# A change to a kernel

A Trainium2 kernel in Tile. Each change is traced through the code before it is run; then its result is given, and at the end why.

## The inputs

From the reference program:

~~~python
D_MODEL = 1024
BATCH = 1
SEQ = 512
DEPTH = 2
GRID_W = 64
CTX_LEN = 256
D_MIX = D_MODEL
D_RWKV = D_MIX // 4
RWKV_HEAD_DIM = 64
RWKV_HEADS = D_RWKV // RWKV_HEAD_DIM
DECAY_LORA = 64
ICL_LORA = 64
D_CONV = D_MIX // 4
CONV_WIDTH = 3
D_ATTN = D_MIX // 2
DIFF_HEAD_DIM = 64
DIFF_V_DIM = 2 * DIFF_HEAD_DIM
DIFF_HEADS = D_ATTN // DIFF_V_DIM
Q_BLOCK = 128
ROPE_THETA = 10000.0
ROPE_AXIS_DIM = DIFF_HEAD_DIM // 2
NORM_EPS = 1e-6
RWKV_GN_EPS = 64e-5
IN_SPLITS = (D_RWKV, D_RWKV, D_RWKV, DECAY_LORA, DECAY_LORA, ICL_LORA, ICL_LORA, D_RWKV,
             D_CONV, D_CONV, D_CONV, D_CONV,
             D_ATTN, D_ATTN, D_ATTN, D_ATTN)
D_IN = 4 * D_RWKV + 2 * DECAY_LORA + 2 * ICL_LORA + 4 * D_CONV + 4 * D_ATTN
CHUNK = 64
N_LEFT_CHUNKS = 8
BAND = (N_LEFT_CHUNKS + 1) * CHUNK
HEAD_DIM = 64
N_HEADS_A = 8
N_HEADS_B = 8
A_W = N_HEADS_A * HEAD_DIM
B_W = N_HEADS_B * HEAD_DIM
MIX_W = A_W + B_W
REL_CLIP = 256
LRU_WIDTH = D_MODEL
LRU_BLOCKS = 4
CONV_WIDTH_2 = 4
def setup_inputs(seed=0):
    out = dict(first_inputs(seed))
    for name, value in second_inputs(seed + 1).items():
        if name != "x":
            out[name + "_2"] = value
    return out
def setup_inputs(seed=0):
    import zlib
    import numpy as np
    out = dict(_drawn_inputs(seed))
    spreads = {}
    factors = {'rwkv_w_up': 5.761,
     'rwkv_ln_g': 3.906,
     'rwkv_ln_b': 30.235,
     'diff_subln_g': 2.734,
     'rg_b_a_2': 58.555,
     'rg_b_i_2': 27.394}
    for name, (base, spread) in spreads.items():
        noise = np.random.default_rng([zlib.crc32(name.encode()), seed]).standard_normal(out[name].shape)
        drawn = base * np.exp(spread * noise) if base else spread * noise
        out[name] = __import__('jax').numpy.asarray(drawn.astype(out[name].dtype))
    for name, factor in factors.items():
        out[name] = (out[name] * factor).astype(out[name].dtype)
    return out
~~~

## The kernel

This version passes the check below. Parts that the changes do not touch are left out, as marked.

~~~python
import math
from contextlib import ExitStack
import numpy as np
import concourse.bass as bass
import concourse.tile as tile
from concourse import mybir
F32 = mybir.dt.float32
F32R = mybir.dt.float32r
AF = mybir.ActivationFunctionType
ALU = mybir.AluOpType
AX = mybir.AxisListType
PSUM = bass.MemoryType.PSUM
DRAM = bass.MemoryType.DRAM
P = 128
D = 1024
KC = 8
TL = 512
TC = 256
T = TL + TC
DEPTH = 2
DFF = 2816
NF = DFF // P
EPS = 1e-6
GN_EPS = 64e-5
def _cols(v):
    v = np.asarray(v, np.float32)
    return v.reshape(v.shape[:-1] + (v.shape[-1] // P, P))
class Pack:
    def __init__(self):
        self.parts, self.off, self.n = [], {}, 0
    def add(self, name, arr):
        arr = np.ascontiguousarray(np.asarray(arr, np.float32))
        assert arr.shape[0] == P and arr.ndim == 2, (name, arr.shape)
        self.off[name] = (self.n, arr.shape[1])
        self.parts.append(arr)
        self.n += arr.shape[1]
    def array(self):
        return np.ascontiguousarray(np.concatenate(self.parts, axis=1))
def rope_tables():
    rows = TL // 64
    row = np.repeat(np.arange(rows, dtype=np.float32), 64)
    col = np.tile(np.arange(64, dtype=np.float32), rows)
# ... lines 43 to 53 left out
def const_pack():
# ... lines 55 to 58 left out
    same = (i[:, None] // 64) == (i[None, :] // 64)
# ... lines 60 to 74 left out
    k.add("db", ((i % 64) // 16)[:, None] == np.arange(4)[None, :])
    tt = np.arange(512)
    k.add("rs0", np.broadcast_to((tt % 64 != 0).astype(np.float32), (P, 512)))
    k.add("rs1", np.broadcast_to((tt % 64 != 63).astype(np.float32), (P, 512)))
    even = (i < 64).astype(np.float32)[:, None]
    k.add("even", even)
    k.add("odd", 1.0 - even)
    cos, sin = rope_tables()
    k.add("cos", cos)
    k.add("sin", sin)
    return k
def param_pack(a):
    k = Pack()
# ... lines 88 to 107 left out
def _wt(w, nk=8):
    K, N = w.shape
    return np.ascontiguousarray(w.reshape(K // (P * nk), nk, P, N // P, P).transpose(3, 0, 2, 1, 4))
# ... lines 111 to 125 left out
    rb = np.pad(a["attn_rel_bias_2"][0], ((0, 0), (127, 127)), mode="edge")
# ... lines 127 to 139 left out
POFF = None
def _offsets():
    z = lambda *s: np.zeros(s, np.float32)
    dummy = dict(norm_pre_g=z(2, D), norm_post_g=z(2, D), mod_b=z(2, 3 * D), rwkv_w0=z(2, 2, 256), rwkv_a0=z(2, 2, 256),
                 rwkv_k_k=z(2, 256), rwkv_k_a=z(2, 256), rwkv_ln_g=z(2, 256), rwkv_ln_b=z(2, 256), rwkv_r_k=z(2, 4, 64),
                 conv_w=z(2, 3, 256), diff_subln_g=z(2, P), diff_lambda=z(2, 4, 64), norm_mix_pre_2=z(2, D),
                 norm_mix_post_2=z(2, D), norm_ffn_pre_2=z(2, D), norm_ffn_post_2=z(2, D), rg_conv_w_2=z(1, 4, 1, D),
                 rg_conv_b_2=z(1, D), rg_lambda_2=z(1, D), rg_b_a_2=z(1, 4, 256), rg_b_i_2=z(1, 4, 256))
    return param_pack(dummy).off, const_pack().off
class Kern:
    def __init__(self, es, tc, ins, out, dbg=None, upto=99):
        self.es, self.tc, self.nc = es, tc, tc.nc
        self.i, self.out, self.dbg_aps, self.upto = ins, out, dbg or {}, upto
        self.poff, self.coff = _offsets()
        self.uid = 0
        self.rb = 1
        self.nax = 3
    def dbg(self, name, ap):
        if name in self.dbg_aps:
            self.nc.sync.dma_start(out=self.dbg_aps[name], in_=ap)
    def pool(self, name, side=None, space=None, es=None):
        self.uid += 1
        kw = dict(name=f"{name}{self.uid}", bufs=1, reuse_waits="tile")
        if side is not None:
            kw["side"] = side
        if space is not None:
            kw["space"] = space
        return (es or self.es).enter_context(self.tc.tile_pool(**kw))
    def t(self, pool, shape, tag, bufs=1, dt=F32):
        self.uid += 1
        return pool.tile(list(shape), dt, tag=tag, name=f"{tag}_{self.uid}", bufs=bufs)
    def setup(self):
        nc = self.nc
        self.cp = self.pool("const")
        self.wp = self.pool("wts")
        n = sum(w for _, w in self.poff.values())
        self.par = self.t(self.cp, [P, n], "par")
        n = sum(w for _, w in self.coff.values())
        self.con = self.t(self.cp, [P, n], "con")
        self.cct = self.t(self.cp, [P, KC, 2], "cct")
        nc.sync.dma_start(out=self.cct, in_=self.i["cc"])
        nc.sync.dma_start(out=self.par, in_=self.i["params"])
    def pc(self, name, j=0, n=1):
        o, w = self.poff[name]
        return self.par[:, o + j:o + j + n]
    def c(self, name):
        o, w = self.coff[name]
        return self.con[:, o:o + w]
    def load_w(self, src, nk=8, ncol=P, gain=None, bufs=(3, 2)):
        nc = self.nc
        raw = self.t(self.wp, [P, nk, ncol], "wraw", bufs[0])
        nc.sync.dma_start(out=raw, in_=src)
        hi = self.t(self.wp, [P, nk, ncol], "whi", bufs[1], F32R)
        lo = self.t(self.wp, [P, nk, ncol], "wlo", bufs[1], F32R)
        nc.scalar.copy(out=hi, in_=raw)
        nc.vector.tensor_tensor(out=lo, in0=raw, in1=hi.bitcast(F32), op=ALU.subtract)
        return hi, lo
    def split(self, hi, lo, src):
        self.nc.scalar.copy(out=hi, in_=src)
        self.nc.vector.tensor_tensor(out=lo, in0=src, in1=hi.bitcast(F32), op=ALU.subtract)
    def gemm(self, ps, wl, mov, total=None):
        nc = self.nc
        tot = sum(nk for _, _, nk in wl)
        kc = 0
        for hi, lo, nk in wl:
            for k in range(nk):
                for (w, sel) in ((hi, 0), (hi, 1), (lo, 0)):
                    for pp, mv in zip(ps, mov):
                        nc.tensor.matmul(pp, lhsT=w[:, k, :], rhs=mv(kc)[sel], start=(kc == 0 and w is hi and sel == 0),
                                         stop=(kc == tot - 1 and w is lo))
                kc += 1
    def rsqrt(self, pool, v, eps, n, tag="rsq", bufs=1, mk=None):
        nc = self.nc
        mk = mk or (lambda s: self.t(pool, [P, n], tag + s, bufs))
        ve, y, tm = mk("v"), mk("y"), mk("t")
        nc.vector.tensor_scalar(out=ve, in0=v, scalar1=float(eps), scalar2=None, op0=ALU.add)
        nc.scalar.activation(y, ve, AF.Ln)
        nc.scalar.activation(y, y, AF.Exp, scale=-0.5)
        nc.vector.tensor_tensor(out=tm, in0=y, in1=y, op=ALU.mult)
        nc.vector.scalar_tensor_tensor(out=tm, in0=tm, scalar=-0.5, in1=ve, op0=ALU.mult, op1=ALU.mult)
        nc.vector.scalar_tensor_tensor(out=y, in0=tm, scalar=1.5, in1=y, op0=ALU.add, op1=ALU.mult)
        return y
    def rw_alloc(self, l, es):
        nc = self.nc
        rp = self.rp = self.pool("rw", es=es)
        R = self.R = {}
        for n in ("r", "k", "v", "m0", "m1", "ks"):
            R[n] = self.t(rp, [P, 2, T], n)
        R["lw"] = self.t(rp, [P, T], "lw")
        R["la"] = self.t(rp, [P, T], "la")
        R["wup"] = self.t(rp, [P, 2, 256], "wup")
        nc.sync.dma_start(out=R["wup"], in_=self.i["wup"][l])
        ev, od = self.c("even"), self.c("odd")
        q = R["coef"] = self.t(rp, [P, 24], "coef")
        nc.vector.tensor_scalar(out=q[:, 0:4], in0=self.pc(f"rwkv_w0{l}", 0, 4), scalar1=0.5, scalar2=None, op0=ALU.mult)
        nc.vector.tensor_scalar(out=q[:, 4:8], in0=self.pc(f"rwkv_a0{l}", 0, 4), scalar1=0.5, scalar2=None, op0=ALU.mult)
        kk, ka = self.pc(f"rwkv_k_k{l}", 0, 2), self.pc(f"rwkv_k_a{l}", 0, 2)
        nc.vector.tensor_scalar(out=q[:, 8:10], in0=kk, scalar1=od, scalar2=ev, op0=ALU.mult, op1=ALU.add)
        nc.vector.tensor_scalar(out=q[:, 10:12], in0=kk, scalar1=ev, scalar2=od, op0=ALU.mult, op1=ALU.add)
        nc.vector.tensor_scalar(out=q[:, 12:14], in0=ka, scalar1=0.5, scalar2=None, op0=ALU.mult)
        nc.vector.tensor_scalar(out=q[:, 14:16], in0=ka, scalar1=-0.5, scalar2=1.0, op0=ALU.mult, op1=ALU.add)
        hf = self.t(rp, [P, 4], "hf")
        nc.vector.tensor_scalar(out=hf[:, 0:1], in0=od, scalar1=-0.5, scalar2=None, op0=ALU.mult)
        nc.vector.tensor_scalar(out=hf[:, 1:2], in0=ev, scalar1=-0.5, scalar2=None, op0=ALU.mult)
        R["hf"] = hf
        for s0, m_oth, hcol in ((16, ev, 0), (20, od, 1)):
            for dst, src in ((s0, 12), (s0 + 2, 14)):
                nc.vector.tensor_scalar(out=q[:, dst:dst + 2], in0=q[:, src:src + 2], scalar1=m_oth, scalar2=hf[:, hcol:hcol + 1],
                                        op0=ALU.mult, op1=ALU.add)
        R["D"], R["DT"], R["X"] = [], [], []
        for i in range(self.rb):
            dd = self.t(rp, [P, 8, 64], f"D{i}")
            dt = self.t(rp, [P, 8, 64], f"DT{i}")
            xx = self.t(rp, [64, 2, 16, 16], f"X{i}")
            nc.gpsimd.memset(dd, 0.0)
            nc.gpsimd.memset(dt, 0.0)
            nc.gpsimd.memset(xx, 0.0)
            for j in range(16):
                nc.gpsimd.memset(xx[:, 0, j, j:j + 1], 1.0)
            R["D"].append(dd)
            R["DT"].append(dt)
            R["X"].append(xx)
        R["state"] = [None, None]
        R["n"] = 0
        R["ys"] = None
    def rw_keys(self, l):
        nc, R, rp = self.nc, self.R, self.rp
        q = R["coef"]
        for hp in range(2):
            for a, b in ((0, 512), (512, T)):
                n = b - a
                sq = self.t(rp, [P, 512], "tmp", 4)
                nc.scalar.activation(sq[:, :n], R["k"][:, hp, a:b], AF.Square, scale=self.pc(f"rwkv_k_k{l}", hp))
                ps = self.t(self.pa, [P, 512], "ax", self.nax)
                nc.tensor.matmul(ps[:, :n], lhsT=self.c("bd"), rhs=sq[:, :n], start=True, stop=True)
                ss = self.t(rp, [P, 512], "tmp", 4)
                nc.vector.tensor_scalar(out=ss[:, :n], in0=ps[:, :n], scalar1=1e-24, scalar2=None, op0=ALU.max)
                nc.scalar.activation(ss[:, :n], ss[:, :n], AF.Ln)
                for j in (0, 1):
                    rn = self.t(rp, [P, 512], "tmp", 4)
                    nc.scalar.activation(rn[:, :n], ss[:, :n], AF.Exp, scale=R["hf"][:, j:j + 1])
                    nc.vector.scalar_tensor_tensor(out=R[f"m{j}"][:, hp, a:b], in0=R["k"][:, hp, a:b],
                                                   scalar=q[:, 8 + 2 * j + hp:9 + 2 * j + hp], in1=rn[:, :n], op0=ALU.mult, op1=ALU.mult)
    def rw_vt(self, tb):
        nc, R, rp = self.nc, self.R, self.rp
        ident = self.c("ident")
        ps = self.t(self.pa, [P, 8, 64], "ax", self.nax)
        vt = self.t(rp, [P, 8, 64], "vt", self.rb)
        for c in range(4):
            for hp in range(2):
                for e in range(2):
                    h = slice(e * 64, e * 64 + 64)
                    nc.tensor.matmul(ps[h, c * 2 + hp, :], lhsT=R["v"][h, hp, tb * 256 + c * 64:tb * 256 + c * 64 + 64], rhs=ident[h, h],
                                     start=True, stop=True)
        nc.scalar.copy(out=vt, in_=ps)
        return vt
    def rw_stage(self, l, d, st, with_y):
        nc, R, rp, pa = self.nc, self.R, self.rp, self.pa
        q = R["coef"]
        tb = st if (d == 0 or st == 0) else 3 - st
        sl = slice(tb * 256, tb * 256 + 256)
        dh = slice(d * 64, d * 64 + 64)
        par = R["n"] % self.rb
        if with_y and R["ys"] is None:
            R["ys"] = self.t(rp, [P, 2, T], "k")
        R["n"] += 1
        tmp = lambda: self.t(rp, [P, 512], "tmp", 4)
        v3 = lambda ap: ap.rearrange("p (a b) -> p a b", a=2)
        outs = []
        for j, src in ((0, "lw"), (1, "la")):
            ps = self.t(pa, [P, 512], "ax", self.nax)
            th = tmp()
            for hp in range(2):
                nc.tensor.matmul(ps[:, hp * 256:hp * 256 + 256], lhsT=R["wup"][dh, j, hp * 128:hp * 128 + 128], rhs=R[src][dh, sl],
                                 start=True, stop=True)
                nc.scalar.activation(th[:, hp * 256:hp * 256 + 256], ps[:, hp * 256:hp * 256 + 256], AF.Tanh, scale=0.5,
                                     bias=q[:, 4 * j + 2 * d + hp:4 * j + 2 * d + hp + 1])
            outs.append(th)
        th, ta = outs
        nc.vector.tensor_scalar(out=th, in0=th, scalar1=1.0, scalar2=-0.5 * math.exp(-0.5), op0=ALU.add, op1=ALU.mult)
        cum = tmp()
        rv = slice(None) if d == 0 else slice(None, None, -1)
        nc.vector.tensor_tensor_scan(out=cum[:, rv], data0=self.c(f"rs{d}")[:, rv], data1=th[:, rv], initial=0.0, op0=ALU.mult, op1=ALU.add)
        pp = self.t(rp, [P, 8, 65], "pp", self.rb)
        pi = self.t(rp, [P, 8, 64], "pi", self.rb)
        cu = cum.rearrange("p (a b) -> p a b", b=64)
        if d == 0:
            pc, pv, edge, last = pp[:, :, 1:65], pp[:, :, 0:64], pp[:, :, 0:1], pp[:, :, 64:65]
        else:
            pc, pv, edge, last = pp[:, :, 0:64], pp[:, :, 1:65], pp[:, :, 64:65], pp[:, :, 0:1]
        nc.gpsimd.memset(edge, 1.0)
        nc.scalar.activation(pc, cu, AF.Exp)
        nc.scalar.activation(pi, cu, AF.Exp, scale=-1.0)
        plast = self.t(rp, [P, 8], "plast", 2)
        nc.vector.tensor_copy(out=plast, in_=last.rearrange("p a b -> p (a b)"))
        G = self.t(rp, [P, 8, 2, 64], "G", self.rb)
        AR = self.t(rp, [P, 8, 2, 64], "AR", self.rb)
        first = (d == 0) if st == 0 else (st == 1)
        for j in range(2):
            f = tmp()
            for hp in range(2):
                nc.vector.tensor_scalar(out=f[:, hp * 256:hp * 256 + 256], in0=ta[:, hp * 256:hp * 256 + 256],
                                        scalar1=q[:, 16 + 4 * j + hp:17 + 4 * j + hp], scalar2=q[:, 18 + 4 * j + hp:19 + 4 * j + hp],
                                        op0=ALU.mult, op1=ALU.add)
            nc.vector.tensor_tensor(out=v3(f), in0=v3(f), in1=R[f"m{j}"][:, :, sl], op=ALU.mult)
            nc.vector.tensor_tensor(out=G[:, :, j, :], in0=f.rearrange("p (a b) -> p a b", b=64), in1=pi, op=ALU.mult)
            if with_y:
                h = slice(0, 64) if j == 0 else slice(64, 128)
                if first:
                    nc.scalar.copy(out=R["ks"][h, :, sl], in_=v3(f)[h])
                else:
                    nc.vector.tensor_tensor(out=R["ks"][h, :, sl], in0=R["ks"][h, :, sl], in1=v3(f)[h], op=ALU.add)
        m4 = lambda n, h: R[n][h, :, sl].rearrange("p a (c s) -> p a c s", s=64)
        p4 = lambda ap: ap.rearrange("p (a c) s -> p a c s", a=2)
        for e in range(2):
            h = slice(e * 64, e * 64 + 64)
            nc.vector.tensor_tensor(out=p4(AR[h, :, 0, :]), in0=m4(f"m{1 - e}", h), in1=p4(pv[h]), op=ALU.mult)
        if with_y:
            nc.vector.tensor_tensor(out=p4(AR[:, :, 1, :]), in0=m4("r", slice(0, P)), in1=p4(pc), op=ALU.mult)
        AS = self.t(rp, [P, 4, 2, 2, 128], "AS", self.rb)
        msk = self.con[:, self.coff[f"ms{d}"][0]:self.coff[f"ms{d}"][0] + 128]
        nn = 128 if with_y else 64
        for cc in range(2):
            for e in range(2):
                h = slice(e * 64, e * 64 + 64)
                ps = self.t(pa, [P, 2, 2, 128], "ax", self.nax)
                for c in range(2):
                    for hp in range(2):
                        u = hp * 4 + cc * 2 + c
                        nc.tensor.matmul(ps[:, c, hp, 0:nn], lhsT=G[h, u, :, :], rhs=AR[h, u, 0:nn // 64, :], start=True, stop=True)
                nc.vector.tensor_tensor(out=AS[:, cc * 2:cc * 2 + 2, :, e, 0:nn].rearrange("p a b n -> p (a b) n"),
                                        in0=ps[:, :, :, 0:nn].rearrange("p a b n -> p (a b) n"),
                                        in1=msk[:, 0:nn].unsqueeze(1).broadcast_to([P, 4, nn]), op=ALU.mult)
        GT = self.t(rp, [P, 4, 2, 128], "GT", self.rb)
        for cc in range(2):
            ps = self.t(pa, [P, 2, 2, 128], "ax", self.nax)
            for c in range(2):
                for hp in range(2):
                    nc.tensor.matmul(ps[:, c, hp, :], lhsT=G[:, hp * 4 + cc * 2 + c, :, :], rhs=self.c("ident"), start=True, stop=True)
            nc.scalar.copy(out=GT[:, cc * 2:cc * 2 + 2, :, :], in_=ps)
        self.uid += 1
        scr = self.dp.tile([64, 256], F32, tag="scr", name=f"scr{self.uid}", bufs=4)
# ... lines 382 to 386 left out
        S = self.t(rp, [64, 16, 16], "S", self.rb)
        nc.sync.dma_start(out=S, in_=scr.rearrange("u (s t) -> u s t", t=16))
        X = R["X"][par]
# ... lines 390 to 397 left out
        nc.scalar.copy(out=X[:, 1, :, :], in_=X[:, 0, :, :].rearrange("p i j -> p j i"))
        scr2 = self.dp.tile([64, 2, 256], F32, tag="scr2", name=f"scrb{self.uid}", bufs=4)
# ... lines 400 to 407 left out
        W = self.t(rp, [P, 8, 64], "W", self.rb)
        ps = self.t(pa, [P, 8, 64], "ax", self.nax)
        for c in range(4):
            for hp in range(2):
                for e in range(2):
                    h = slice(64 - e * 64, 128 - e * 64)
                    nc.tensor.matmul(ps[h, c * 2 + hp, :], lhsT=AS[h, c, hp, e, 0:64], rhs=Dm[h, c * 2 + hp, :], start=True, stop=True)
        nc.vector.tensor_tensor(out=W, in0=ps, in1=self.c(f"mo{1 - d}").unsqueeze(1).broadcast_to([P, 8, 64]), op=ALU.mult)
        cur = DT
        for it in range(3):
            ps = self.t(pa, [P, 8, 64], "ax", self.nax)
            nx = self.t(rp, [P, 8, 64], "TT" if it == 2 else "Yn", self.rb if it == 2 else 2)
            for u in range(8):
                for e in range(2):
                    h = slice(e * 64, e * 64 + 64)
                    nc.tensor.matmul(ps[h, u, :], lhsT=W[h, u, :], rhs=cur[h, u, :], start=True, stop=True)
            nc.vector.tensor_tensor(out=nx, in0=ps, in1=DT, op=ALU.add)
            cur = nx
        TT = cur
        UV = self.t(rp, [P, 4, 2, 2, 64], "UV", self.rb)
        vt = self.rw_vt(tb)
        for e in range(2):
            h = slice(e * 64, e * 64 + 64)
            nc.scalar.copy(out=UV[h, :, :, e, :].rearrange("p c a n -> p (c a) n"), in_=vt[h])
        yp = self.t(pa, [P, 2, 4, 64], "yp", 1) if with_y else None
        for c in (range(4) if d == 0 else range(3, -1, -1)):
            S0 = R["state"][d]
# ... lines 435 to 465 left out
            if with_y:
                for hp in range(2):
                    for e in range(2):
                        h = slice(e * 64, e * 64 + 64)
                        nc.tensor.matmul(yp[h, hp, c, :], lhsT=UV[:, c, hp, e, :], rhs=AS[:, c, hp, e, 64:128], start=True, stop=S0 is None)
                        if S0 is not None:
                            nc.tensor.matmul(yp[h, hp, c, :], lhsT=S0[h, hp, :], rhs=AR[h, hp * 4 + c, 1, :], start=False, stop=True)
        if with_y:
            y3 = yp.rearrange("p a c s -> p a (c s)")
            if first:
                nc.scalar.copy(out=R["ys"][:, :, sl], in_=y3)
            else:
                nc.vector.tensor_tensor(out=R["ys"][:, :, sl], in0=R["ys"][:, :, sl], in1=y3, op=ALU.add)
    def rw_readout(self, l, tb, zsrc, dst):
        nc, R, rp, pa = self.nc, self.R, self.rp, self.pa
        sl = slice(tb * 256, tb * 256 + 256)
        tmp = lambda: self.t(rp, [P, 512], "tmp", 4)
        v3 = lambda ap: ap.rearrange("p (a b) -> p a b", a=2)
        ax = lambda: self.t(pa, [P, 512], "ax", self.nax)
        ps = ax()
        yc = tmp()
        for hp in range(2):
            nc.tensor.matmul(ps[:, hp * 256:hp * 256 + 256], lhsT=self.c("cen"), rhs=R["ys"][:, hp, sl], start=True, stop=True)
        nc.scalar.copy(out=yc, in_=ps)
        sq = tmp()
        nc.scalar.activation(sq, ps, AF.Square, scale=0.125)
        ps = ax()
        nc.tensor.matmul(ps, lhsT=self.c("bd"), rhs=sq, start=True, stop=True)
        rs = self.rsqrt(rp, ps, GN_EPS, 512, mk=lambda s: tmp())
        nc.vector.tensor_tensor(out=yc, in0=yc, in1=rs, op=ALU.mult)
        bp = tmp()
        for hp in range(2):
            s = slice(hp * 256, hp * 256 + 256)
            nc.vector.tensor_scalar(out=yc[:, s], in0=yc[:, s], scalar1=self.pc(f"rwkv_ln_g{l}", hp), scalar2=self.pc(f"rwkv_ln_b{l}", hp),
                                    op0=ALU.mult, op1=ALU.add)
            nc.vector.scalar_tensor_tensor(out=bp[:, s], in0=R["ks"][:, hp, sl], scalar=self.pc(f"rwkv_r_k{l}", hp), in1=R["r"][:, hp, sl],
                                           op0=ALU.mult, op1=ALU.mult)
        ps = ax()
        nc.tensor.matmul(ps, lhsT=self.c("bd"), rhs=bp, start=True, stop=True)
        bo = tmp()
        nc.vector.tensor_tensor(out=v3(bo), in0=v3(ps), in1=R["v"][:, :, sl], op=ALU.mult)
        nc.vector.tensor_tensor(out=yc, in0=yc, in1=bo, op=ALU.add)
        z = tmp()
        col = slice(512, 768) if tb == 0 else slice(tb * 256 - 256, tb * 256)
        for hp in range(2):
            nc.sync.dma_start(out=z[:, hp * 256:hp * 256 + 256], in_=zsrc[hp][:, col])
        nc.vector.tensor_tensor(out=yc, in0=yc, in1=z, op=ALU.mult)
        for hp in range(2):
            nc.sync.dma_start(out=dst[hp][:, col], in_=yc[:, hp * 256:hp * 256 + 256])
    def mod_setup(self):
        nc = self.nc
        sc = self.t(self.cp, [P, KC, 2], "silc")
        nc.scalar.activation(sc, self.cct, AF.Tanh, scale=0.5)
        nc.vector.scalar_tensor_tensor(out=sc.rearrange("p a b -> p (a b)"), in0=sc.rearrange("p a b -> p (a b)"), scalar=1.0,
                                       in1=self.cct.rearrange("p a b -> p (a b)"), op0=ALU.add, op1=ALU.mult)
        nc.vector.tensor_scalar(out=sc, in0=sc, scalar1=0.5, scalar2=None, op0=ALU.mult)
        self.c4 = self.t(self.cp, [P, KC, 4], "c4", 1, F32R)
        nc.scalar.copy(out=self.c4[:, :, 0:2], in_=sc)
        nc.vector.tensor_tensor(out=self.c4[:, :, 2:4], in0=sc, in1=self.c4[:, :, 0:2].bitcast(F32), op=ALU.subtract)
        self.mod = [self.t(self.cp, [P, 24, 2], f"mod{l}") for l in range(2)]
    def mod_block(self, l, nb):
        nc = self.nc
        ps = self.t(self.pm, [P, 512], "mm", self.nmm)
# ... lines 529 to 531 left out
                kc = pcx * 2 + k
                nc.tensor.matmul(ps[0:4, :], lhsT=self.c4[:, kc, :], rhs=hi[:, k, :], start=kc == 0, stop=False)
                nc.tensor.matmul(ps[0:4, :], lhsT=self.c4[:, kc, :], rhs=lo[:, k, :], start=False, stop=kc == 7)
        row = self.t(self.cp, [4, 512], "modrow", 1)
        nc.scalar.copy(out=row, in_=ps[0:4, :])
        pt = self.t(self.pm, [P, 4, 2], "mm", self.nmm)
        for c in range(4):
            nc.tensor.matmul(pt[:, c, :], lhsT=row[:, c * 128:c * 128 + 128], rhs=self.c("sel4")[0:4, :], start=True, stop=True)
        nc.vector.tensor_tensor(out=self.mod[l][:, nb * 4:nb * 4 + 4, :], in0=pt,
                                in1=self.pc(f"mod_b{l}", nb * 4, 4).unsqueeze(2).broadcast_to([P, 4, 2]), op=ALU.add)
    def prenorm_mod(self, l, x, hp_):
        nc = self.nc
# ... lines 544 to 553 left out
        rs = [self.rsqrt(tp, v[g][:, 0:s.stop - s.start], EPS, s.stop - s.start, tag=f"pn{g}") for s, g in grp]
        G = self.t(tp, [P, KC, 2], "G1")
# ... lines 556 to 564 left out
        return hi, lo
    def proj(self, w, lat=True, ctx=True):
        hi, lo = self.h
        wh, wl = self.load_w(w)
        ps, mv = [], []
        out = [None, None]
        for g, (on, s) in enumerate(((lat, slice(0, 512)), (ctx, slice(512, 768)))):
            if on:
                t = self.t(self.pm, [P, 512], "mm", self.nmm)[:, 0:s.stop - s.start]
                out[g] = t
                ps.append(t)
                mv.append(lambda kc, s=s: (hi[:, kc, s], lo[:, kc, s]))
        self.gemm(ps, [(wh, wl, 8)], mv)
        return out
    def silu2(self, dst, ps, pool):
        nc = self.nc
        n = ps.shape[-1]
        th = self.t(pool, [P, 512], "sth", 1)[:, 0:n]
        nc.scalar.activation(th, ps, AF.Tanh, scale=0.5)
        nc.vector.scalar_tensor_tensor(out=dst, in0=th, scalar=1.0, in1=ps, op0=ALU.add, op1=ALU.mult)
    def layer(self, l):
        nc, tc = self.nc, self.tc
        last = l == DEPTH - 1
        W = self.i["win"][l]
        dt = lambda nm, n=T: self.dp.tile([P, n], F32, tag=f"{nm}_{l}", name=f"{nm}_{l}", bufs=1)
        D_ = dict()
        for n in ("zr0", "zr1", "yr0", "yr1", "yc0", "yc1"):
            D_[n] = dt(n)
        for h in range(4):
            for n in ("q", "k", "z"):
                D_[f"{n}{h}"] = dt(f"{n}{h}")
        for b in range(6):
            D_[f"v{b}"] = dt(f"v{b}", 512)
        self.D_ = D_
        ctxo = not last
        with ExitStack() as es:
# ... lines 601 to 621 left out
            else:
                self.xs = self.dp.tile([P, KC, TL], F32, tag="xs", name="xs", bufs=1)
                nc.sync.dma_start(out=self.xs, in_=self.x[:, :, 0:512])
                self.xes.close()
            st = self.pool("st", es=es)
            ST = lambda: self.t(st, [P, T], "st", 3)
            self.rw_alloc(l, es)
            R = self.R
            def rput(dst, ps):
                nc.scalar.copy(out=dst[:, 256:768], in_=ps[0]) if ps[0] is not None else None
                if ps[1] is not None:
                    nc.vector.tensor_copy(out=dst[:, 0:256], in_=ps[1])
            for hp in range(2):
                rput(R["k"][:, hp, :], self.proj(W[2 + hp]))
            self.rw_keys(l)
            for hp in range(2):
                rput(R["v"][:, hp, :], self.proj(W[4 + hp]))
            ps = self.proj(W[6])
            nc.scalar.activation(R["lw"][:, 256:768], ps[0], AF.Tanh)
            nc.scalar.activation(R["lw"][:, 0:256], ps[1], AF.Tanh)
            rput(R["la"], self.proj(W[7]))
            for hp in range(2):
                rput(R["r"][:, hp, :], self.proj(W[hp], ctx=ctxo))
            for hp in range(2):
                ps = self.proj(W[8 + hp], ctx=ctxo)
                s = ST()
                self.silu2(s[:, 0:512], ps[0], st)
                n = 512
                if ctxo:
                    self.silu2(s[:, 512:768], ps[1], st)
                    n = T
                nc.gpsimd.tensor_scalar(out=s[:, 0:n], in0=s[:, 0:n], scalar1=0.5, scalar2=None, op0=ALU.mult)
                nc.sync.dma_start(out=D_[f"zr{hp}"][:, 0:n], in_=s[:, 0:n])
            for stg in range(3):
                for d in range(2):
                    self.rw_stage(l, d, stg, with_y=ctxo or stg > 0)
            for tb in range(0 if ctxo else 1, 3):
                self.rw_readout(l, tb, (D_["zr0"], D_["zr1"]), (D_["yr0"], D_["yr1"]))
            seqs = ((0, 512, 0), (512, 768, 1)) if ctxo else ((0, 512, 0),)
            for j in range(2):
                pc_ = self.proj(W[12 + j], ctx=ctxo)
                u = ST()
                for a, b, g in seqs:
                    nc.scalar.copy(out=u[:, a:b], in_=pc_[g])
                ph = self.proj(W[14 + j], ctx=ctxo)
                for a, b, g in seqs:
                    nc.vector.tensor_tensor(out=u[:, a:b], in0=ph[g], in1=u[:, a:b], op=ALU.mult)
# ... lines 669 to 735 left out
    def attn_phase(self, l, es):
        nc = self.nc
        last = l == DEPTH - 1
        D_ = self.D_
        lam0 = 0.8 - 0.6 * math.exp(-0.3 * l)
        yp = self.pool("yhl", es=es)
        self.yh = [(self.t(yp, [P, T], f"yhi{c}", 1, F32R), self.t(yp, [P, T], f"ylo{c}", 1, F32R)) for c in range(8)]
        n = TL if last else T
        with ExitStack() as e2:
# ... lines 745 to 747 left out
            AXT = lambda: self.t(pa, [P, 512], "ax", 4)
# ... lines 749 to 753 left out
            ex = self.t(ap, [P, 2], "ex")
            nc.scalar.activation(ex, pl[:, 0:2], AF.Exp)
            nlam = self.t(ap, [P, 1], "nlam")
            nc.vector.tensor_tensor(out=nlam, in0=ex[:, 1:2], in1=ex[:, 0:1], op=ALU.subtract)
            nc.vector.tensor_scalar(out=nlam, in0=nlam, scalar1=-lam0, scalar2=None, op0=ALU.add)
            sg = self.t(ap, [P, 1], "sg")
            nc.vector.tensor_scalar(out=sg, in0=self.pc(f"subln{l}"), scalar1=0.5 * (1.0 - lam0), scalar2=None, op0=ALU.mult)
            for c, nm in enumerate(("yr0", "yr1", "yc0", "yc1")):
                y = self.t(ap, [P, T], "yl", 2)
                nc.sync.dma_start(out=y[:, 0:n], in_=D_[nm][:, 0:n])
                self.split(self.yh[c][0][:, 0:n], self.yh[c][1][:, 0:n], y[:, 0:n])
            for h in range(4):
                qk = {}
                for nm in ("q", "k"):
                    m = T if nm == "k" else n
                    raw = self.t(ap, [P, T], "qkr", 2)
                    nc.sync.dma_start(out=raw[:, 0:m], in_=D_[f"{nm}{h}"][:, 0:m])
                    a, b = self.t(ap, [P, T], nm + "hi", 2, F32R), self.t(ap, [P, T], nm + "lo", 2, F32R)
# ... lines 772 to 780 left out
                for qp in range(2 if last else 3):
# ... lines 782 to 786 left out
                    for qi in range(2):
# ... lines 788 to 808 left out
                        A = self.t(ap, [P, T], "A", 2)
# ... lines 810 to 815 left out
                                nc.tensor.transpose(pt[:, (b - b0) * 128:(b - b0) * 128 + 128], A[:, b * 128:b * 128 + 128], self.c("ident"))
# ... lines 817 to 837 left out
        last = l == DEPTH - 1
# ... lines 839 to 871 left out
    def stats(self, x, n=KC):
        nc = self.nc
        v = self.t(self.pm, [P, 512], "mm", self.nmm)
        for kc in range(n):
            sq = self.t(self.np_, [P, 512], "sq", 2)
            nc.scalar.activation(sq, x[:, kc, :], AF.Square, scale=1.0 / 32)
            nc.tensor.matmul(v, lhsT=self.c("ones"), rhs=sq, start=kc == 0, stop=kc == n - 1)
        return v
# ... lines 880 to 882 left out
        rs = self.rsqrt(self.np_, v, EPS, 512, tag="rsq")
# ... lines 884 to 890 left out
    def proj2(self, w):
        hi, lo = self.h
        wh, wl = self.load_w(w)
        ps = self.t(self.pm, [P, 512], "mm", self.nmm)
        self.gemm([ps], [(wh, wl, 8)], [lambda kc: (hi[:, kc, :], lo[:, kc, :])])
        return ps
# ... lines 897 to 908 left out
        rs = self.rsqrt(self.np_, acc, EPS, 512, tag="rsq")
# ... lines 910 to 912 left out
    def second_setup(self, es):
        nc = self.nc
        self.pm = self.pool("pm2", space=PSUM, es=es)
        self.nmm = 3
        self.np_ = self.pool("nrm", es=es)
        self.hp_ = self.pool("h2", es=es)
    def attn2(self):
        nc = self.nc
        with ExitStack() as es:
            pa = self.pool("pa2", space=PSUM, es=es)
            AXT = lambda: self.t(pa, [P, 512], "ax", 4)
# ... lines 924 to 970 left out
            self.gemm_out(lambda m: [(self.i["wout2"][m], 8)], lambda kc: yh[kc], "norm_mix_post_2", 0, es)
    def chunk_attn(self, ap, AXT, qk, h, hd, vhi, vlo, c64):
        nc = self.nc
        (qh, ql), (kh, kl) = qk
# ... lines 975 to 997 left out
                nc.tensor.transpose(pt[:, b * 128:b * 128 + 128], s[:, b * 128:b * 128 + 128], self.c("ident"))
# ... lines 999 to 1006 left out
        return po
    def stick_attn(self, ap, AXT, qk, h, vhi, vlo, c64, tri, m8):
        nc = self.nc
        (qh, ql), (kh, kl) = qk
# ... lines 1011 to 1062 left out
    def rglru(self):
        nc = self.nc
        with ExitStack() as es:
# ... lines 1066 to 1068 left out
            with ExitStack() as e2:
                rp = self.pool("rg", es=e2)
                self.prenorm("norm_mix_pre_2", 1)
                W = lambda tag, b=2: self.t(rp, [P, 512], tag, b)
# ... lines 1073 to 1145 left out
def build(tc, aps, out, dbg=None, upto=99):
    with ExitStack() as es:
        K = Kern(es, tc, aps, out, dbg, upto)
        K.setup()
        K.dp = K.pool("dram", space=DRAM)
# ... lines 1151 to 1169 left out
def kernel(**inputs):
# ... lines 1171 to 1174 left out
    aps = {k[3:-5]: nc.dram_tensor(k, v.shape, mybir.dt.from_np(v.dtype), kind="ExternalInput").ap() for k, v in arrays.items()}
    out = nc.dram_tensor("out_0_dram", (P, KC, TL), F32, kind="ExternalOutput").ap()
# ... lines 1177 to 1182 left out
~~~

## The check

Each version is built for the chip and then run in the instruction-level simulator with its race detector on. The run must end, and the outputs must be finite and agree with the reference within bounds. A version can fail by a data race, a semaphore race, a deadlock, NaN or inf, wrong values, a read of memory that it has not written, or a refusal by the build. The simulator fills memory that was never written with NaN and refuses most reads of bytes that still belong to an earlier tile. Tile gives a tile its slot at its first write; tiles of one tag take their slots in the order in which the code first writes them, while other ready work may be reordered; a deadlock over slots is found when the kernel is built.

## Change 1, to the kernel above

~~~diff
--- before.py
+++ after.py
@@ -75,7 +75,6 @@
     k.add("db", ((i % 64) // 16)[:, None] == np.arange(4)[None, :])
     tt = np.arange(512)
     k.add("rs0", np.broadcast_to((tt % 64 != 0).astype(np.float32), (P, 512)))
-    k.add("rs1", np.broadcast_to((tt % 64 != 63).astype(np.float32), (P, 512)))
     even = (i < 64).astype(np.float32)[:, None]
     k.add("even", even)
     k.add("odd", 1.0 - even)
@@ -153,6 +152,8 @@
         self.poff, self.coff = _offsets()
         self.uid = 0
         self.rb = 1
+        self.cb = 2
+        self.nst = 5
         self.nax = 3
     def dbg(self, name, ap):
         if name in self.dbg_aps:
@@ -223,8 +224,8 @@
         nc = self.nc
         rp = self.rp = self.pool("rw", es=es)
         R = self.R = {}
-        for n in ("r", "k", "v", "m0", "m1", "ks"):
-            R[n] = self.t(rp, [P, 2, T], n)
+        for n in ("r", "v", "m0", "m1", "ks0", "ks1", "ys0", "ys1"):
+            R[n] = self.dp.tile([P, 2, T], F32, tag=f"rw{n}_{l}", name=f"rw{n}_{l}", bufs=1)
         R["lw"] = self.t(rp, [P, T], "lw")
         R["la"] = self.t(rp, [P, T], "la")
         R["wup"] = self.t(rp, [P, 2, 256], "wup")
@@ -261,35 +262,41 @@
             R["X"].append(xx)
         R["state"] = [None, None]
         R["n"] = 0
-        R["ys"] = None
-    def rw_keys(self, l):
+    def rw_keys(self, l, ks, st):
         nc, R, rp = self.nc, self.R, self.rp
         q = R["coef"]
+        lns = []
         for hp in range(2):
+            sq = self.t(st, [P, T], "st", self.nst)
+            nc.scalar.activation(sq, ks[hp], AF.Square, scale=self.pc(f"rwkv_k_k{l}", hp))
             for a, b in ((0, 512), (512, T)):
-                n = b - a
-                sq = self.t(rp, [P, 512], "tmp", 4)
-                nc.scalar.activation(sq[:, :n], R["k"][:, hp, a:b], AF.Square, scale=self.pc(f"rwkv_k_k{l}", hp))
                 ps = self.t(self.pa, [P, 512], "ax", self.nax)
-                nc.tensor.matmul(ps[:, :n], lhsT=self.c("bd"), rhs=sq[:, :n], start=True, stop=True)
-                ss = self.t(rp, [P, 512], "tmp", 4)
-                nc.vector.tensor_scalar(out=ss[:, :n], in0=ps[:, :n], scalar1=1e-24, scalar2=None, op0=ALU.max)
-                nc.scalar.activation(ss[:, :n], ss[:, :n], AF.Ln)
-                for j in (0, 1):
-                    rn = self.t(rp, [P, 512], "tmp", 4)
-                    nc.scalar.activation(rn[:, :n], ss[:, :n], AF.Exp, scale=R["hf"][:, j:j + 1])
-                    nc.vector.scalar_tensor_tensor(out=R[f"m{j}"][:, hp, a:b], in0=R["k"][:, hp, a:b],
-                                                   scalar=q[:, 8 + 2 * j + hp:9 + 2 * j + hp], in1=rn[:, :n], op0=ALU.mult, op1=ALU.mult)
+                nc.tensor.matmul(ps[:, :b - a], lhsT=self.c("bd"), rhs=sq[:, a:b], start=True, stop=True)
+                nc.vector.tensor_scalar(out=sq[:, a:b], in0=ps[:, :b - a], scalar1=1e-24, scalar2=None, op0=ALU.max)
+            lns.append(sq)
+        for hp in range(2):
+            nc.scalar.activation(lns[hp], lns[hp], AF.Ln)
+        for hp in range(2):
+            for j in (0, 1):
+                rn = self.t(st, [P, T], "st", self.nst)
+                nc.scalar.activation(rn, lns[hp], AF.Exp, scale=R["hf"][:, j:j + 1])
+                nc.vector.scalar_tensor_tensor(out=rn, in0=ks[hp], scalar=q[:, 8 + 2 * j + hp:9 + 2 * j + hp], in1=rn, op0=ALU.mult, op1=ALU.mult)
+                nc.sync.dma_start(out=R[f"m{j}"][:, hp, :], in_=rn)
+    def rw_load(self, n, tb, bufs):
+        t = self.t(self.rp, [P, 2, 256], "l" + n, bufs)
+        self.nc.sync.dma_start(out=t, in_=self.R[n][:, :, tb * 256:tb * 256 + 256])
+        return t
     def rw_vt(self, tb):
         nc, R, rp = self.nc, self.R, self.rp
         ident = self.c("ident")
         ps = self.t(self.pa, [P, 8, 64], "ax", self.nax)
         vt = self.t(rp, [P, 8, 64], "vt", self.rb)
+        vl = self.rw_load("v", tb, 1)
         for c in range(4):
             for hp in range(2):
                 for e in range(2):
                     h = slice(e * 64, e * 64 + 64)
-                    nc.tensor.matmul(ps[h, c * 2 + hp, :], lhsT=R["v"][h, hp, tb * 256 + c * 64:tb * 256 + c * 64 + 64], rhs=ident[h, h],
+                    nc.tensor.matmul(ps[h, c * 2 + hp, :], lhsT=vl[h, hp, c * 64:c * 64 + 64], rhs=ident[h, h],
                                      start=True, stop=True)
         nc.scalar.copy(out=vt, in_=ps)
         return vt
@@ -300,11 +307,10 @@
         sl = slice(tb * 256, tb * 256 + 256)
         dh = slice(d * 64, d * 64 + 64)
         par = R["n"] % self.rb
-        if with_y and R["ys"] is None:
-            R["ys"] = self.t(rp, [P, 2, T], "k")
-        R["n"] += 1
         tmp = lambda: self.t(rp, [P, 512], "tmp", 4)
         v3 = lambda ap: ap.rearrange("p (a b) -> p a b", a=2)
+        ml = [self.rw_load(f"m{j}", tb, 2) for j in range(2)]
+        rl = self.rw_load("r", tb, 1) if with_y else None
         outs = []
         for j, src in ((0, "lw"), (1, "la")):
             ps = self.t(pa, [P, 512], "ax", self.nax)
@@ -319,7 +325,7 @@
         nc.vector.tensor_scalar(out=th, in0=th, scalar1=1.0, scalar2=-0.5 * math.exp(-0.5), op0=ALU.add, op1=ALU.mult)
         cum = tmp()
         rv = slice(None) if d == 0 else slice(None, None, -1)
-        nc.vector.tensor_tensor_scan(out=cum[:, rv], data0=self.c(f"rs{d}")[:, rv], data1=th[:, rv], initial=0.0, op0=ALU.mult, op1=ALU.add)
+        nc.vector.tensor_tensor_scan(out=cum[:, rv], data0=self.c("rs0"), data1=th[:, rv], initial=0.0, op0=ALU.mult, op1=ALU.add)
         pp = self.t(rp, [P, 8, 65], "pp", self.rb)
         pi = self.t(rp, [P, 8, 64], "pi", self.rb)
         cu = cum.rearrange("p (a b) -> p a b", b=64)
@@ -330,33 +336,29 @@
         nc.gpsimd.memset(edge, 1.0)
         nc.scalar.activation(pc, cu, AF.Exp)
         nc.scalar.activation(pi, cu, AF.Exp, scale=-1.0)
-        plast = self.t(rp, [P, 8], "plast", 2)
+        plast = self.t(rp, [P, 8], "plast", 3)
         nc.vector.tensor_copy(out=plast, in_=last.rearrange("p a b -> p (a b)"))
         G = self.t(rp, [P, 8, 2, 64], "G", self.rb)
-        AR = self.t(rp, [P, 8, 2, 64], "AR", self.rb)
-        first = (d == 0) if st == 0 else (st == 1)
+        AR = self.t(rp, [P, 8, 2, 64], "AR", self.cb)
         for j in range(2):
             f = tmp()
             for hp in range(2):
                 nc.vector.tensor_scalar(out=f[:, hp * 256:hp * 256 + 256], in0=ta[:, hp * 256:hp * 256 + 256],
                                         scalar1=q[:, 16 + 4 * j + hp:17 + 4 * j + hp], scalar2=q[:, 18 + 4 * j + hp:19 + 4 * j + hp],
                                         op0=ALU.mult, op1=ALU.add)
-            nc.vector.tensor_tensor(out=v3(f), in0=v3(f), in1=R[f"m{j}"][:, :, sl], op=ALU.mult)
+            nc.vector.tensor_tensor(out=v3(f), in0=v3(f), in1=ml[j], op=ALU.mult)
             nc.vector.tensor_tensor(out=G[:, :, j, :], in0=f.rearrange("p (a b) -> p a b", b=64), in1=pi, op=ALU.mult)
             if with_y:
                 h = slice(0, 64) if j == 0 else slice(64, 128)
-                if first:
-                    nc.scalar.copy(out=R["ks"][h, :, sl], in_=v3(f)[h])
-                else:
-                    nc.vector.tensor_tensor(out=R["ks"][h, :, sl], in0=R["ks"][h, :, sl], in1=v3(f)[h], op=ALU.add)
-        m4 = lambda n, h: R[n][h, :, sl].rearrange("p a (c s) -> p a c s", s=64)
+                nc.sync.dma_start(out=R[f"ks{d}"][h, :, sl], in_=v3(f)[h])
+        m4 = lambda t, h: t[h].rearrange("p a (c s) -> p a c s", s=64)
         p4 = lambda ap: ap.rearrange("p (a c) s -> p a c s", a=2)
         for e in range(2):
             h = slice(e * 64, e * 64 + 64)
-            nc.vector.tensor_tensor(out=p4(AR[h, :, 0, :]), in0=m4(f"m{1 - e}", h), in1=p4(pv[h]), op=ALU.mult)
+            nc.vector.tensor_tensor(out=p4(AR[h, :, 0, :]), in0=m4(ml[1 - e], h), in1=p4(pv[h]), op=ALU.mult)
         if with_y:
-            nc.vector.tensor_tensor(out=p4(AR[:, :, 1, :]), in0=m4("r", slice(0, P)), in1=p4(pc), op=ALU.mult)
-        AS = self.t(rp, [P, 4, 2, 2, 128], "AS", self.rb)
+            nc.vector.tensor_tensor(out=p4(AR[:, :, 1, :]), in0=m4(rl, slice(0, P)), in1=p4(pc), op=ALU.mult)
+        AS = self.t(rp, [P, 4, 2, 2, 128], "AS", self.cb)
         msk = self.con[:, self.coff[f"ms{d}"][0]:self.coff[f"ms{d}"][0] + 128]
         nn = 128 if with_y else 64
         for cc in range(2):
@@ -370,7 +372,7 @@
                 nc.vector.tensor_tensor(out=AS[:, cc * 2:cc * 2 + 2, :, e, 0:nn].rearrange("p a b n -> p (a b) n"),
                                         in0=ps[:, :, :, 0:nn].rearrange("p a b n -> p (a b) n"),
                                         in1=msk[:, 0:nn].unsqueeze(1).broadcast_to([P, 4, nn]), op=ALU.mult)
-        GT = self.t(rp, [P, 4, 2, 128], "GT", self.rb)
+        GT = self.t(rp, [P, 4, 2, 128], "GT", self.cb)
         for cc in range(2):
             ps = self.t(pa, [P, 2, 2, 128], "ax", self.nax)
             for c in range(2):
@@ -416,7 +418,7 @@
         cur = DT
         for it in range(3):
             ps = self.t(pa, [P, 8, 64], "ax", self.nax)
-            nx = self.t(rp, [P, 8, 64], "TT" if it == 2 else "Yn", self.rb if it == 2 else 2)
+            nx = self.t(rp, [P, 8, 64], "TT" if it == 2 else "Yn", self.cb if it == 2 else 2)
             for u in range(8):
                 for e in range(2):
                     h = slice(e * 64, e * 64 + 64)
@@ -424,7 +426,7 @@
             nc.vector.tensor_tensor(out=nx, in0=ps, in1=DT, op=ALU.add)
             cur = nx
         TT = cur
-        UV = self.t(rp, [P, 4, 2, 2, 64], "UV", self.rb)
+        UV = self.t(rp, [P, 4, 2, 2, 64], "UV", self.cb)
         vt = self.rw_vt(tb)
         for e in range(2):
             h = slice(e * 64, e * 64 + 64)
@@ -471,47 +473,47 @@
                         if S0 is not None:
                             nc.tensor.matmul(yp[h, hp, c, :], lhsT=S0[h, hp, :], rhs=AR[h, hp * 4 + c, 1, :], start=False, stop=True)
         if with_y:
-            y3 = yp.rearrange("p a c s -> p a (c s)")
-            if first:
-                nc.scalar.copy(out=R["ys"][:, :, sl], in_=y3)
-            else:
-                nc.vector.tensor_tensor(out=R["ys"][:, :, sl], in0=R["ys"][:, :, sl], in1=y3, op=ALU.add)
-    def rw_readout(self, l, tb, zsrc, dst):
-        nc, R, rp, pa = self.nc, self.R, self.rp, self.pa
+            y3 = tmp()
+            nc.scalar.copy(out=y3, in_=yp.rearrange("p a c s -> p (a c s)"))
+            nc.sync.dma_start(out=R[f"ys{d}"][:, :, sl], in_=v3(y3))
+    def rw_readout(self, l, tb, zsrc, pool, ax, put):
+        nc, R = self.nc, self.R
         sl = slice(tb * 256, tb * 256 + 256)
-        tmp = lambda: self.t(rp, [P, 512], "tmp", 4)
         v3 = lambda ap: ap.rearrange("p (a b) -> p a b", a=2)
-        ax = lambda: self.t(pa, [P, 512], "ax", self.nax)
+        T_ = lambda n: self.t(pool, [P, 512], "ro" + n, 1)
+        def load(n, src):
+            t = T_(n)
+            nc.sync.dma_start(out=v3(t), in_=src[:, :, sl])
+            return t
+        yc, y1 = load("y0", R["ys0"]), load("y1", R["ys1"])
+        nc.vector.tensor_tensor(out=yc, in0=yc, in1=y1, op=ALU.add)
         ps = ax()
-        yc = tmp()
-        for hp in range(2):
-            nc.tensor.matmul(ps[:, hp * 256:hp * 256 + 256], lhsT=self.c("cen"), rhs=R["ys"][:, hp, sl], start=True, stop=True)
+        nc.tensor.matmul(ps, lhsT=self.c("cen"), rhs=yc, start=True, stop=True)
         nc.scalar.copy(out=yc, in_=ps)
-        sq = tmp()
-        nc.scalar.activation(sq, ps, AF.Square, scale=0.125)
+        nc.scalar.activation(y1, ps, AF.Square, scale=0.125)
         ps = ax()
-        nc.tensor.matmul(ps, lhsT=self.c("bd"), rhs=sq, start=True, stop=True)
-        rs = self.rsqrt(rp, ps, GN_EPS, 512, mk=lambda s: tmp())
+        nc.tensor.matmul(ps, lhsT=self.c("bd"), rhs=y1, start=True, stop=True)
+        rs = self.rsqrt(pool, ps, GN_EPS, 512, mk=lambda s: T_("g" + s))
         nc.vector.tensor_tensor(out=yc, in0=yc, in1=rs, op=ALU.mult)
-        bp = tmp()
+        bp, k1 = load("k0", R["ks0"]), load("k1", R["ks1"])
+        rl, vl = load("r", R["r"]), load("v", R["v"])
+        nc.vector.tensor_tensor(out=bp, in0=bp, in1=k1, op=ALU.add)
         for hp in range(2):
             s = slice(hp * 256, hp * 256 + 256)
             nc.vector.tensor_scalar(out=yc[:, s], in0=yc[:, s], scalar1=self.pc(f"rwkv_ln_g{l}", hp), scalar2=self.pc(f"rwkv_ln_b{l}", hp),
                                     op0=ALU.mult, op1=ALU.add)
-            nc.vector.scalar_tensor_tensor(out=bp[:, s], in0=R["ks"][:, hp, sl], scalar=self.pc(f"rwkv_r_k{l}", hp), in1=R["r"][:, hp, sl],
+            nc.vector.scalar_tensor_tensor(out=bp[:, s], in0=bp[:, s], scalar=self.pc(f"rwkv_r_k{l}", hp), in1=rl[:, s],
                                            op0=ALU.mult, op1=ALU.mult)
         ps = ax()
         nc.tensor.matmul(ps, lhsT=self.c("bd"), rhs=bp, start=True, stop=True)
-        bo = tmp()
-        nc.vector.tensor_tensor(out=v3(bo), in0=v3(ps), in1=R["v"][:, :, sl], op=ALU.mult)
-        nc.vector.tensor_tensor(out=yc, in0=yc, in1=bo, op=ALU.add)
-        z = tmp()
+        nc.vector.tensor_tensor(out=vl, in0=ps, in1=vl, op=ALU.mult)
+        nc.vector.tensor_tensor(out=yc, in0=yc, in1=vl, op=ALU.add)
         col = slice(512, 768) if tb == 0 else slice(tb * 256 - 256, tb * 256)
         for hp in range(2):
-            nc.sync.dma_start(out=z[:, hp * 256:hp * 256 + 256], in_=zsrc[hp][:, col])
-        nc.vector.tensor_tensor(out=yc, in0=yc, in1=z, op=ALU.mult)
+            nc.sync.dma_start(out=k1[:, hp * 256:hp * 256 + 256], in_=zsrc[hp][:, col])
+        nc.vector.scalar_tensor_tensor(out=yc, in0=yc, scalar=0.5, in1=k1, op0=ALU.mult, op1=ALU.mult)
         for hp in range(2):
-            nc.sync.dma_start(out=dst[hp][:, col], in_=yc[:, hp * 256:hp * 256 + 256])
+            put(hp, col, yc[:, hp * 256:hp * 256 + 256])
     def mod_setup(self):
         nc = self.nc
         sc = self.t(self.cp, [P, KC, 2], "silc")
@@ -532,7 +534,7 @@
                 kc = pcx * 2 + k
                 nc.tensor.matmul(ps[0:4, :], lhsT=self.c4[:, kc, :], rhs=hi[:, k, :], start=kc == 0, stop=False)
                 nc.tensor.matmul(ps[0:4, :], lhsT=self.c4[:, kc, :], rhs=lo[:, k, :], start=False, stop=kc == 7)
-        row = self.t(self.cp, [4, 512], "modrow", 1)
+        row = self.t(self.wp, [4, 512], "wraw", 3)
         nc.scalar.copy(out=row, in_=ps[0:4, :])
         pt = self.t(self.pm, [P, 4, 2], "mm", self.nmm)
         for c in range(4):
@@ -588,7 +590,7 @@
         W = self.i["win"][l]
         dt = lambda nm, n=T: self.dp.tile([P, n], F32, tag=f"{nm}_{l}", name=f"{nm}_{l}", bufs=1)
         D_ = dict()
-        for n in ("zr0", "zr1", "yr0", "yr1", "yc0", "yc1"):
+        for n in ("zr0", "zr1", "yc0", "yc1"):
             D_[n] = dt(n)
         for h in range(4):
             for n in ("q", "k", "z"):
@@ -624,24 +626,32 @@
                 nc.sync.dma_start(out=self.xs, in_=self.x[:, :, 0:512])
                 self.xes.close()
             st = self.pool("st", es=es)
-            ST = lambda: self.t(st, [P, T], "st", 3)
+            ST = lambda: self.t(st, [P, T], "st", self.nst)
             self.rw_alloc(l, es)
             R = self.R
             def rput(dst, ps):
-                nc.scalar.copy(out=dst[:, 256:768], in_=ps[0]) if ps[0] is not None else None
+                if ps[0] is not None:
+                    nc.scalar.copy(out=dst[:, 256:768], in_=ps[0])
                 if ps[1] is not None:
                     nc.vector.tensor_copy(out=dst[:, 0:256], in_=ps[1])
+            ks = []
             for hp in range(2):
-                rput(R["k"][:, hp, :], self.proj(W[2 + hp]))
-            self.rw_keys(l)
-            for hp in range(2):
-                rput(R["v"][:, hp, :], self.proj(W[4 + hp]))
+                ks.append(ST())
+                rput(ks[hp], self.proj(W[2 + hp]))
+            self.rw_keys(l, ks, st)
             ps = self.proj(W[6])
             nc.scalar.activation(R["lw"][:, 256:768], ps[0], AF.Tanh)
             nc.scalar.activation(R["lw"][:, 0:256], ps[1], AF.Tanh)
             rput(R["la"], self.proj(W[7]))
-            for hp in range(2):
-                rput(R["r"][:, hp, :], self.proj(W[hp], ctx=ctxo))
+            for n, base, cx in (("r", 0, ctxo), ("v", 4, True)):
+                for hp in range(2):
+                    s = ST()
+                    rput(s, self.proj(W[base + hp], ctx=cx))
+                    o = 0 if cx else 256
+                    nc.sync.dma_start(out=R[n][:, hp, o:T], in_=s[:, o:T])
+            for stg in range(3):
+                for d in range(2):
+                    self.rw_stage(l, d, stg, with_y=ctxo or stg > 0)
             for hp in range(2):
                 ps = self.proj(W[8 + hp], ctx=ctxo)
                 s = ST()
@@ -650,13 +660,7 @@
                 if ctxo:
                     self.silu2(s[:, 512:768], ps[1], st)
                     n = T
-                nc.gpsimd.tensor_scalar(out=s[:, 0:n], in0=s[:, 0:n], scalar1=0.5, scalar2=None, op0=ALU.mult)
                 nc.sync.dma_start(out=D_[f"zr{hp}"][:, 0:n], in_=s[:, 0:n])
-            for stg in range(3):
-                for d in range(2):
-                    self.rw_stage(l, d, stg, with_y=ctxo or stg > 0)
-            for tb in range(0 if ctxo else 1, 3):
-                self.rw_readout(l, tb, (D_["zr0"], D_["zr1"]), (D_["yr0"], D_["yr1"]))
             seqs = ((0, 512, 0), (512, 768, 1)) if ctxo else ((0, 512, 0),)
             for j in range(2):
                 pc_ = self.proj(W[12 + j], ctx=ctxo)
@@ -758,8 +762,11 @@
             nc.vector.tensor_scalar(out=nlam, in0=nlam, scalar1=-lam0, scalar2=None, op0=ALU.add)
             sg = self.t(ap, [P, 1], "sg")
             nc.vector.tensor_scalar(out=sg, in0=self.pc(f"subln{l}"), scalar1=0.5 * (1.0 - lam0), scalar2=None, op0=ALU.mult)
-            for c, nm in enumerate(("yr0", "yr1", "yc0", "yc1")):
-                y = self.t(ap, [P, T], "yl", 2)
+            for tb in range(1 if last else 0, 3):
+                self.rw_readout(l, tb, (D_["zr0"], D_["zr1"]), ap, AXT,
+                                lambda hp, col, y: self.split(self.yh[hp][0][:, col], self.yh[hp][1][:, col], y))
+            for c, nm in ((2, "yc0"), (3, "yc1")):
+                y = self.t(ap, [P, T], "qkr", 2)
                 nc.sync.dma_start(out=y[:, 0:n], in_=D_[nm][:, 0:n])
                 self.split(self.yh[c][0][:, 0:n], self.yh[c][1][:, 0:n], y[:, 0:n])
             for h in range(4):
~~~

### Trace

1. Hunks in order.
 - `const_pack`: constant `rs1` dropped, 512 columns (2048 bytes).
 - `__init__`: adds `cb = 2`, `nst = 5`.
 - `rw_alloc`: `r, v, m0, m1, ks0, ks1, ys0, ys1` become DRAM tiles in `self.dp`; `k`, `ks` and `ys` leave SBUF.
 - `rw_keys`: works in `st` tiles and stores m0/m1 by DMA.
 - `rw_load` is new: tags `lm0`, `lm1`, `lr`, `lv`. `rw_vt` reads `vl`.
 - `rw_stage`: the `R["n"]` increment goes, `ml`/`rl` are loaded, both scans use `rs0`, `plast` gets 3, and AR, AS, GT, TT, UV get 2. ks and ys are stored per direction.
 - `rw_readout`: moves to the attention phase, in nine `ro*` tags.
 - `mod_block`: `row` moves to tag `wraw`.
 - `layer`: k, r, v go through `ST()`, the stages come before z, and the 0.5 scale goes.
 - `attn_phase`: the readout writes `yh[0]` and `yh[1]` through `split`; yc uses tag `qkr`.

2. Does `rs0` serve the reverse scan? For d=1 the scan's element i lands at column 511-i. The old operand was `rs1` at 511-i, zero when (511-i)%64 == 63, i.e. when i%64 == 0. For i=0, column 511 gave 0; for i=63, column 448 gave 1; for i=64, column 447 gave 0 (447%64=63). `rs0[i]` is zero exactly at i%64==0, and it is now read forward. The values are identical, and both operands have 512 elements.

3. Slot demand of tag `st` with `nst` 5. The first writes are ks0, ks1, sq0, sq1, rn(0,0): five slots full. rn(0,1) needs a slot while ks0 is still to be read by its own `scalar_tensor_tensor`. Would it be forced onto ks0's slot? The old readout on four `tmp` slots answers: yc, sq, ve, y, then tm as fifth, while yc is still read by `in0=yc, in1=rs`. Strict rotation would have locked there, so a slot comes from whichever tile is released. rn(0,0) is released by its DMA into `R["m0"][:, 0, :]`, and rn(0,1) takes that slot. The same holds for (1,0); by then ks0 and sq0 are free as well. The later r, v and z tiles have nothing permanent ahead of them. No cycle.

4. Values in `rw_keys`. `rput(ks[hp], ...)` fills 256:768 and 0:256, because `proj` defaults to both groups. Square over 768 columns is followed by two matmuls of 512 and 256 columns, each within one bank. `tensor_scalar` overwrites `sq[:, a:b]` after the matmul reads it, a dependency Tile tracks. Ln, then Exp with `hf` column j, then the same coefficients 8+2j+hp: the same product as before, whose output now overwrites `rn` at equal addresses and is stored.

5. Coverage of the DRAM tiles. In layer 0 r and v have o=0. In layer 1 r has cx False, so s holds 256:768 and the store is `s[:, 256:T]`. Readers of r: `rl` only when `with_y`, i.e. st 1, 2. d=0 gives tb 1, 2; d=1 gives tb 2, 1; all at column 256 or above. v has cx True, so tb=0 is valid for the stage that has no y. m0/m1 are complete. ys and ks: layer 0 writes tb 0,1,2 for each d; layer 1 writes 1,2 for each d, and the readout starts at 1. In ks, j=0 writes rows 0:64 and j=1 rows 64:128, so both halves exist before `load("k0")`.

6. Does the sum survive? Formerly the first visit copied and the second added; now each direction has its own tile and the readout adds ys0+ys1 and ks0+ks1. Each (d, tb) pair occurs once. `y3` flattens yp [2,4,64] to 512 columns, and `v3` gives a by c*64+s, the same order as `p a (c s)`.

7. `par = R["n"] % self.rb`: n stays 0 and rb is 1, so par was always 0. The printed text has no other reader of `R["n"]`; lines 382-386, 390-397, 400-407 and 435-465 are left out.

8. `tmp` slots in a stage: th, ta, cum, f0 fill four. f1 waits for th, released by the scan. f0 is held until the ks DMA finishes, which for its data waits only on f0's own writer and the DRAM tile. y3 comes after all of these. `lm0`/`lm1` have two slots and `lr`/`lv` one, released by AR's product and by the vt matmuls; neither of those needs a later load. Closed.

9. Operands. `m4(ml[1 - e], h)` is [64,2,4,64], with `pv[h]` on the same partitions, so the two SBUF inputs share a quadrant. `vl[h, ...]` and `ident[h, h]` start together. In the readout, `in0=ps, in1=vl` has one PSUM input, as the Trainium skill's PSUM page demands. DMAs touch only SBUF and DRAM; y leaves PSUM through the scalar copy first.

10. Readout tags: `roy0, roy1, rogv, rogy, rogt, rok0, rok1, ror, rov` are distinct, one slot each. For tb+1, `roy0` waits for `split` of the last yc, and no earlier instruction needs a later tile. `k1` is refilled with z after the bp addition reads it: a tracked write after read. z columns: tb=0 gives 512:768 (layer 0 only), tb=1 0:256, tb=2 256:512, all stored to zr before the attention phase. For layer 1 n=512 covers them.

11. The factor 0.5: `silu2` gives (1+tanh)·x without the half. The gpsimd scale is gone, and the readout's `scalar=0.5` restores it exactly. The yh columns match what the yr tiles held in the same order, and `split` makes the same hi/lo pair.

12. `row` in `wraw`: 2048 bytes against 4096 for a weight, with bufs 3 as `load_w` uses by default. The next raw load may wait for `row`, but `row` depends only on matmuls over already split weights, so no circle. The `load_w` call in `mod_block` is left out.

13. Space in the recurrent phase. Added: AR 4096, AS 8192, GT 4096, TT 2048, UV 4096, loads 12288, st 6144 = 40960. Removed: six tiles of 6144 = 36864, rs1 2048, modrow 2048 = 40960. Only `plast`, 32 bytes, is over, before padding. Attention: nine tags give 18432, minus yl 6144 and minus 4096 of constants, about 8 KiB of growth. The total cannot be formed, since most of that pool's tiles are in left-out lines; this stays open.

14. Weighing. The index, coverage and slot questions all close. Left are the attention pool's space and unseen uses of dropped names. The riskiest new access is the readout's load of ys, ks and r from DRAM in layer 1, closed by `for tb in range(1 if last else 0, 3)` together with `s[:, o:T]`. The forecast is that the version should build and agree with the reference.

Verdict before the run: it passes the check (chance of passing: 80 in 100).

### Result

The version passed the check.

## Why change 1 passed

A near version deadlocked:

~~~text
DeadlockException: Deadlock detected!
Tile pp_254_1416 (needed by I-1418, InstMemset from kernel.py::336) is waiting for a slot of tag 'pp' of pool 'rw105' (bufs=1); all of that tag's slots are held by pp_178_1026.
Tile st_132_633 (needed by I-634, InstActivation from kernel.py::282) is waiting for a slot of tag 'st' of pool 'st104' (bufs=4); all of that tag's slots are held by st_114_497, st_120_556, st_126_615, st_129_623.
Tile mm_162_892 (needed by I-894, InstMatmult from kernel.py::209) is waiting for a slot of tag 'mm' of pool 'pm7' (bufs=4); all of that tag's slots are held by mm_150_772, mm_151_773, mm_156_832, mm_157_833.
[cut]
~~~

From that version to this one:

~~~diff
--- before.py
+++ after.py
@@ -154,5 +154,5 @@
         self.rb = 1
         self.cb = 2
-        self.nst = 4
+        self.nst = 5
         self.nax = 3
     def dbg(self, name, ap):
@@ -311,5 +311,5 @@
         v3 = lambda ap: ap.rearrange("p (a b) -> p a b", a=2)
         ml = [self.rw_load(f"m{j}", tb, 2) for j in range(2)]
-        rl = self.rw_load("r", tb, 2) if with_y else None
+        rl = self.rw_load("r", tb, 1) if with_y else None
         outs = []
         for j, src in ((0, "lw"), (1, "la")):
@@ -535,5 +535,5 @@
                 nc.tensor.matmul(ps[0:4, :], lhsT=self.c4[:, kc, :], rhs=hi[:, k, :], start=kc == 0, stop=False)
                 nc.tensor.matmul(ps[0:4, :], lhsT=self.c4[:, kc, :], rhs=lo[:, k, :], start=False, stop=kc == 7)
-        row = self.t(self.cp, [4, 512], "modrow", 1)
+        row = self.t(self.wp, [4, 512], "wraw", 3)
         nc.scalar.copy(out=row, in_=ps[0:4, :])
         pt = self.t(self.pm, [P, 4, 2], "mm", self.nmm)
~~~

The place most likely to break is the `st` pool inside `rw_keys`. `ks[0]`, `ks[1]` and the two `sq` tiles (kept in `lns`) are all alive when the first `rn` is written by `nc.scalar.activation(rn, lns[hp], AF.Exp, ...)`. `ks[0]` is released only after its `scalar_tensor_tensor`, which reads `rn`, and `lns[0]` only after its second Exp. So the loop needs a fifth slot, and `self.nst = 5` supplies it. `rn` then leaves by DMA, and its slot serves the next `rn`.

The near version had `self.nst = 4`. Its message shows an activation needing `st_132_633` while `st_114_497, st_120_556, st_126_615, st_129_623` hold all four slots. These are very likely `ks[0]`, `ks[1]` and the two `sq` tiles. The `pp` and `mm` waits are likely downstream: m1 is never stored complete, so the stage's AR product waits on its load, and later projections cannot be copied into `st` tiles.

The `lr` and `modrow` edits save 2048 bytes each, which covers the 3072 bytes of the extra slot. They do not bear on the cycle. The rule, that a tile holds its slot until its last use (for these tiles a read), comes from the code and the message.

On a chip. No chip run of this version is shown, and a pass in the simulator leaves that open.

The trace in hindsight. The forecast was right. Step 3 decided it: it counted "ks0, ks1, sq0, sq1, rn(0,0): five slots full" and showed that the fifth slot recirculates through the DMA. It did not say that four slots would lock. Step 5 is false at "Readers of r: `rl` only when `with_y`": the readout also reads it, by `load("r", R["r"])`, but for tb 1 and 2 in layer 1, columns 256 and above, which are written. The totals of step 13 recount to 40960 bytes on both sides, with 32 more for `plast`. The pass settles its open doubt about attention space, and for this build the left-out lines of steps 7 and 12. Step 14 named the DRAM loads as riskiest; the near run points to the `st` count.

To carry over. When SBUF-resident tensors are turned into tiles of a small shared tag, count the tiles of that tag still awaiting a reader at each first write. The slots must exceed by at least one the tiles whose release depends on the tile about to be written.
